# A change to a kernel

A Trainium2 kernel in raw Bass for eight cores. Each change is traced through the code before it is run; then its result is given, and at the end why.

## The inputs

From the reference program:

~~~python
D_MODEL = 1024
BATCH = 8
SEQ = 2048
DEPTH = 1
GDN_HEADS = 8
GDN_HEAD_DIM = 128
GDN_WIDTH = GDN_HEADS * GDN_HEAD_DIM
GDN_CONV = 4
CHUNK = 64
CONV_WIDTH = 1024
SHORT_CONV = 3
MIX_WIDTH = GDN_WIDTH + CONV_WIDTH
EPS = 1e-6
PROJ_SPLITS = (
    3 * GDN_WIDTH,
    GDN_WIDTH,
    GDN_HEADS,
    GDN_HEADS,
    CONV_WIDTH,
    CONV_WIDTH,
    CONV_WIDTH,
    CONV_WIDTH,
)
PROJ_WIDTH = sum(PROJ_SPLITS)
def setup_inputs(seed: int = 0) -> dict:
    key = jax.random.key(seed)
    ks = jax.random.split(key, 12)
    f32 = jnp.float32
    x = jax.random.normal(ks[0], (BATCH, SEQ, D_MODEL), f32)
    norm_in_w = 1.0 + 0.02 * jax.random.normal(ks[1], (DEPTH, D_MODEL), f32)
    w_in = jax.random.normal(ks[2], (DEPTH, D_MODEL, PROJ_WIDTH), f32) * D_MODEL ** -0.5
    conv_qkv_w = jax.random.normal(ks[3], (DEPTH, GDN_CONV, 3 * GDN_WIDTH), f32) * GDN_CONV ** -0.5
    A_log = jnp.log(jax.random.uniform(ks[4], (DEPTH, GDN_HEADS), f32, minval=1.0, maxval=16.0))
    dt = jnp.exp(jax.random.uniform(ks[5], (DEPTH, GDN_HEADS), f32,
                                    minval=math.log(1e-3), maxval=math.log(1e-1)))
    dt_bias = dt + jnp.log(-jnp.expm1(-dt))
    gdn_norm_w = 1.0 + 0.02 * jax.random.normal(ks[6], (DEPTH, GDN_HEAD_DIM), f32)
    conv_w = jax.random.normal(ks[7], (DEPTH, SHORT_CONV, CONV_WIDTH), f32) * SHORT_CONV ** -0.5
    conv_b = 0.01 * jax.random.normal(ks[8], (DEPTH, CONV_WIDTH), f32)
    w_out = jax.random.normal(ks[9], (DEPTH, MIX_WIDTH, D_MODEL), f32) * MIX_WIDTH ** -0.5
    final_norm_w = 1.0 + 0.02 * jax.random.normal(ks[10], (D_MODEL,), f32)
    return {"x": x, "norm_in_w": norm_in_w, "w_in": w_in, "conv_qkv_w": conv_qkv_w,
            "A_log": A_log, "dt_bias": dt_bias, "gdn_norm_w": gdn_norm_w,
            "conv_w": conv_w, "conv_b": conv_b, "w_out": w_out,
            "final_norm_w": final_norm_w}
~~~

## The kernel

This version passes the check below. Parts that the changes do not touch are left out, as marked.

~~~python
import numpy as np
from contextlib import ExitStack
import concourse.bass as bass
import concourse.mybir as mybir
from concourse.bass_utils import run_bass_kernel_spmd
F32 = mybir.dt.float32
BF16 = mybir.dt.bfloat16
F32R = mybir.dt.float32r
AF = mybir.ActivationFunctionType
ALU = mybir.AluOpType
L = 2048
D = 1024
NT = 16
EPS = 1e-6
NEG = -30000.0
NH = 8
NU = NH * 4
NXT = 6
T = 20.0
# ... lines 20 to 23 left out
WINDOW = 23.4
# ... lines 25 to 27 left out
KEYS_AT, SCAN, TILE = 62.2, 64.4, 5.0
NORM_AT, ROOT_AT, OUT_AT = 83.6, 86.7, 88.3
NFILL = 8
# ... lines 31 to 36 stand in the diff
    live = []
    for s in streams:
        at = next(s, None)
        if at is not None:
            live.append([at, len(live), s])
    while live:
        first = min(live, key=lambda e: (e[0], e[1]))
        at = next(first[2], None)
        if at is None:
            live.remove(first)
        else:
            first[0] = at
def bank_table():
# ... lines 50 to 62 left out
        for i, at in INV.items():
            uses.append((o + at, o + at + 1.6, (i, n)))
    for m in range(32):
        for i in range(4):
            at = conv_at(m) + 2.0 * i
            uses.append((at, at + (3.4 if m < NFILL else 8.0), ("c%d" % i, m)))
    for t in range(NT):
        for half in range(2):
            at = T_OUT + 4.0 * (2 * t + half)
# ... lines 72 to 83 left out
class Count:
    def __init__(self, sem):
        self.sem = sem
        self.n = 0
    def up(self, instruction):
        self.n += 1
        instruction.then_inc(self.sem, 1)
        return self.n
    def wait(self, engine):
        engine.wait_ge(self.sem, self.n)
def build_nc():
    nc = bass.Bass("TRN2", target_bir_lowering=False)
    def din(name, shape):
        return nc.dram_tensor(name, list(shape), F32, kind="ExternalInput").ap()
    x_d = din("x", [L, D])
# ... lines 99 to 108 left out
    dtb_d = din("dtb", [1, 8])
    ident_d = din("ident", [128, 128])
    ltri_d = din("ltri", [128, 128])
    mneg_d = din("mneg", [128, 128])
    offm_d = din("offm", [128, 128])
# ... lines 114 to 120 stand in the diff
    esE = ExitStack()
    esG = ExitStack()
    esD = ExitStack()
    def sb(name, shape, dt=F32):
        return es.enter_context(nc.sbuf_tensor("s_" + name, list(shape), dt))
    def sbe(name, shape, dt=F32):
        return esE.enter_context(nc.sbuf_tensor("s_" + name, list(shape), dt))
    def sbg(name, shape, dt=F32):
        return esG.enter_context(nc.sbuf_tensor("s_" + name, list(shape), dt))
    def sbd(name, shape, dt=F32):
        return esD.enter_context(nc.sbuf_tensor("s_" + name, list(shape), dt))
# ... lines 132 to 137 stand in the diff
    identb = sb("identb", [128, 128], BF16)
    ltri = sb("ltri", [128, 128])
    ones = sb("ones", [128, 128])
    onesr = sb("onesr", [128, 128], F32R)
    mneg = sb("mneg", [128, 128])
# ... lines 143 to 146 left out
    cqw = sb("cqw", [128, 96])
    cw = sb("cw", [128, 24])
    cb = sb("cb", [128, 8])
    alog = sb("alog", [128, 8])
    dtb = sb("dtb", [128, 8])
    nexpA = sb("nexpA", [128, 8])
    wsm = sb("wsm", [128, 8, 16], BF16)
    st1 = sb("st1", [128, NT, 4])
    wbuf = [sb(f"wbuf{i}", [128, 8, 512], BF16) for i in range(2)]
    PB = [es.enter_context(nc.psum_tensor(f"p_pb{i}", [128, 512], F32)) for i in range(8)]
    xp = {s: sbd("xp" + s, [128, 515], F32R) for s in "kqv"}
    dg = {s: sbd("dg" + s, [128, 4, 128], F32R) for s in "kqv"}
    Grow = [sbd(f"Grow{i}", [128, 512]) for i in range(2)]
    Dm = [sbd(f"Dm{i}", [128, 512]) for i in range(2)]
# ... lines 161 to 176 stand in the diff
    Vs = sbg("Vs", [128, 3, 4, 128], F32R)
    AQ = sbg("AQ", [128, 4, 4, 128], F32R)
# ... lines 179 to 181 left out
    gc = sbg("gc", [128, 8, NT])
    glb = sbg("glb", [128, 8, NT])
    beta = sbg("beta", [128, 8, NT])
    ec = sbg("ec", [128, 8, NT])
    nec = sbg("nec", [128, 8, NT])
    ed = sbg("ed", [128, 8, NT])
    egl = sbg("egl", [128, 8, NT])
# ... lines 189 to 198 left out
    UV = sbg("UV", [128, 2, 4, 128], F32R)
    W = [sbg(f"W{i}", [128, 4, 128], F32R) for i in range(2)]
# ... lines 201 to 206 stand in the diff
    esG.close()
    esD.close()
    Csb = [sb(f"Csb{i}", [128, 512]) for i in range(2)]
    xp3 = sb("xp3", [128, 514])
    acc3 = [sb(f"acc3{i}", [128, 512]) for i in range(2)]
# ... lines 212 to 221 left out
    id_in, nw_in, c_sp, c_pool = sem("id_in"), sem("nw_in"), sem("c_sp"), sem("c_pool")
    x_in = [sem(f"x_in{i}") for i in range(NXT)]
    w_in = [sem(f"w_in{i}") for i in range(2)]
    wo_in = [sem(f"wo_in{i}") for i in range(4)]
    fn_in = sem("fn_in")
    xr_in = [sem(f"xr_in{i}") for i in range(3)]
    y_out = [sem(f"y_out{i}") for i in range(3)]
    g_out, x_out, uv_out, uv_in = (sem(n) for n in ("g_out", "x_out", "uv_out", "uv_in"))
# ... lines 230 to 239 stand in the diff
    tail_ok, dg_ok = sem("tail_ok"), sem("dg_ok")
    td_ok, dm_ok, ec_ok, qc_ok, nk_ok, pk_ok, sk_ok, xoff_ok, uvb_ok, uv_ok, s0_ok, o2_ok, q2_ok, rn_ok, mix_ok = (
        sem(n) for n in ("td_ok", "dm_ok", "ec_ok", "qc_ok", "nk_ok", "pk_ok", "sk_ok", "xoff_ok", "uvb_ok", "uv_ok", "s0_ok",
                         "o2_ok", "q2_ok", "rn_ok", "mix_ok"))
    xp30_ok, conv_ok, acc3_ok, mixc_ok, sq3_ok, ms3_ok, rs3_ok, y_ok = (
        sem(n) for n in ("xp30_ok", "conv_ok", "acc3_ok", "mixc_ok", "sq3_ok", "ms3_ok", "rs3_ok", "y_ok"))
    own_act, own_dve, own_pool = sem("own_act"), sem("own_dve"), sem("own_pool")
    N_SP = 16 * 11
    N_POOL = 16
    def blk(tb):
        return slice(tb * 512, (tb + 1) * 512)
    def tok(t):
        return slice(t * 128, (t + 1) * 128)
# ... lines 253 to 284 left out
            wait_chain_read(h, k - 1, 3, 1)
    with nc.Block() as block:
# ... lines 287 to 293 stand in the diff
            for out, in_ in ((ltri[:], ltri_d), (mneg[:], mneg_d), (offm[:], offm_d), (diagm[:], diagm_d),
                             (id16[:].rearrange("p a b -> p (a b)"), id16_d), (gnw[:], gnw_d), (cqw[:], cqw_d), (cw[:], cw_d),
# ... lines 296 to 314 stand in the diff
                wait_read(sp, ("G0", n))
                wait_read(sp, ("G1", n))
                rows = bass.AP(scr_x.tensor, s * 66048, [[128, 128], [16512, 4], [1, 128]])
                sp.dma_start(out=rows, in_=Xf[:].bitcast(F32)).then_inc(x_out, 16)
                yield T * n + 18.8
                if n >= 2:
                    sp.wait_ge(uvb_ok, n - 1)
                sp.wait_ge(x_out, 16 * (n + 1))
                diag = bass.AP(scr_x.tensor, s * 66048, [[16 * 128 + 16, 32], [128, 16], [1, 16]])
                sp.dma_start(out=Xb[s][:], in_=diag).then_inc(xb_in[s], 16)
                yield T * n + BACK + 0.6
                sp.wait_ge(uvb_ok, n + 1)
                sp.dma_start(out=scr_uv[s], in_=UVb[s][:].rearrange("p a u b -> p (a u b)")).then_inc(uv_out, 16)
                yield T * n + BACK + 2.0
                sp.wait_ge(uv_out, 16 * (n + 1))
                if n:
# ... lines 331 to 337 stand in the diff
                sp.dma_start(out=xr[t][:], in_=x_d[tok(t), :]).then_inc(xr_in[t], 16)
            for t in range(NT):
                if t + 2 < NT:
                    if t + 2 >= 3:
                        wait_read(sp, ("o0", t - 1))
                        wait_read(sp, ("o1", t - 1))
                    sp.dma_start(out=xr[(t + 2) % 3][:], in_=x_d[tok(t + 2), :]).then_inc(xr_in[(t + 2) % 3], 16)
                sp.wait_ge(y_ok, t + 1)
                sp.dma_start(out=y_d[tok(t), :], in_=yt[t % 3][:]).then_inc(y_out[t % 3], 16)
            for i in range(3):
                sp.wait_ge(y_out[i], 16 * len(range(i, NT, 3)))
        @block.gpsimd
        def _(pool):
            own = Count(own_pool)
            pool.dma_start(out=wsm[:], in_=wsm_d.rearrange("(c p) n -> p c n", p=128)).then_inc(c_pool, 16)
            pool.memset(ones[:], 1.0).then_inc(ones_ok, 1)
            def load_w(n, quarter):
                if quarter == 0 and 2 <= n <= NH + 1:
                    wait_full(pool, ("Z", 4 * (n - 2) + 3))
                elif quarter == 0 and n > NH + 1:
                    wait_full(pool, ("c3", 4 * (n - 2 - NH) + 3))
                c = slice(2 * quarter, 2 * quarter + 2)
                pool.dma_start(out=wbuf[n % 2][:, c, :], in_=wsg_d[n].rearrange("(c p) n -> p c n", p=128)[:, c, :]).then_inc(
                    w_in[n % 2], 16)
            def taps(hd, s):
                g = "qkv".index(s) * 8 + hd
                for j in range(4):
                    i = pool.tensor_scalar(out=dg[s][:, j, :], in0=ident[:], scalar1=cqw[:, j * 24 + g:j * 24 + g + 1],
                                           scalar2=1.0, op0=ALU.mult, op1=ALU.mult)
                i.then_inc(dg_ok, 1)
            def heads(n):
                for s in "kqv":
# ... lines 370 to 373 left out
                    if n % 4 == 3:
                        pool.memset(xp[s][:, 0:3].bitcast(F32), 0.0).then_inc(tail_ok, 1)
# ... lines 376 to 378 left out
            def weights(n):
                yield T * n + WEIGHTS
                load_w(n // 4 + 1, n % 4)
            def gram(n):
# ... lines 383 to 387 left out
            def parts(n):
# ... lines 389 to 401 left out
                for i in range(15, 0, -1):
                    yield T * n + SOLVE + (16 - i)
                    own.wait(pool)
                    own.up(pool.tensor_tensor(out=tw[:, 0:i, i:16], in0=x[:, 0:i, i:i + 1].to_broadcast([32, i, 16 - i]),
                                              in1=u[:, i:i + 1, i:16].to_broadcast([32, i, 16 - i]), op=ALU.mult))
                    own.wait(pool)
# ... lines 408 to 410 left out
                own.wait(pool)
                pool.tensor_copy(out=UVb[n % 2][:, :, 1, :], in_=u.rearrange("p a b -> p b a")).then_inc(uvb_ok, 1)
            def decayed(n):
# ... lines 414 to 417 left out
                    pool.wait_ge(full[7], n - 2)
                pool.tensor_tensor(out=qc[n % 3][:], in0=kq[:, 2 + n % 4, :].bitcast(F32), in1=Ec[:],
# ... lines 420 to 430 stand in the diff
                    pool.wait_ge(mix_ok, NU)
                pool.dma_start(out=wo[:, q4 * 4:(q4 + 1) * 4, :],
                               in_=wout_d.rearrange("(g p) n -> p g n", p=128)[:, q4 * 4:(q4 + 1) * 4, :]).then_inc(
                    wo_in[q4], 16)
            def conv(m):
                c, tb = divmod(m, 4)
                a = m % 2
                if tb == 0:
                    yield conv_at(m) + 0.4
                    if m == 0:
                        wait_full(pool, ("Cv", NU - 1))
                    else:
                        pool.wait_ge(acc3_ok, m)
                    pool.memset(xp3[:, 0:2], 0.0).then_inc(xp30_ok, 1)
                    if c + 1 < 8:
                        for quarter in range(4):
                            load_w(NH + c + 1, quarter)
                yield conv_at(m) + 7.9
                wait_read(pool, ("c2", m))
                pool.wait_ge(acc3_ok, m + 1)
                own.up(pool.tensor_tensor(out=acc3[a][:], in0=Bsb[a][:], in1=acc3[a][:], op=ALU.mult))
                yield conv_at(m) + 8.7
# ... lines 453 to 465 stand in the diff
                    pe.wait_ge(hTd_ok, t - 1)
# ... lines 467 to 492 stand in the diff
                col = {"q": 0, "k": 128, "v": 256}
                def projection(s):
                    key = ("P" + s, n)
                    for c in range(8):
                        yield T * n + PROJ[s] + 0.4 * c
# ... lines 498 to 503 stand in the diff
                    filled(key, i)
                def conv(s):
                    key = ("C" + s, n)
                    for j in range(4):
                        yield T * n + CONV[s] + 0.55 * j
                        if j == 0:
                            pe.wait_ge(dg_ok, 3 * hd + "kqv".index(s) + 1)
                            pe.wait_ge(tail_ok, 3 * n + "kqv".index(s) + 1)
                            wait_read(pe, ("P" + s, n))
                            wait_free(pe, key)
                        i = pe.matmul(bank(key)[:, :], lhsT=dg[s][:, j, :], rhs=xp[s][:, j:j + 512], start=(j == 0), stop=(j == 3))
                    filled(key, i)
# ... lines 516 to 528 left out
            def gram(n):
# ... lines 530 to 556 left out
            def invert(n):
# ... lines 558 to 592 left out
            def scan(n):
                r = n % 4
                for j in range(4):
                    t = 4 * r + j
                    s = Sst[t % 2]
                    at = T * n + SCAN + TILE * j
# ... lines 599 to 609 left out
                    pe.matmul(PB[b][:, 0:128], lhsT=Wk[:, j, :], rhs=s[:], start=False, stop=True).then_inc(full[b], 1)
# ... lines 611 to 614 left out
                    pe.matmul(PB[b][:, 0:128], lhsT=Ks[r][:, j, :], rhs=yv[j % 2][:], start=True, stop=True).then_inc(full[b], 1)
                    yield at + 2.5
                    if j == 0:
# ... lines 618 to 623 stand in the diff
            def norms(n):
                yield T * n + NORM_AT
# ... lines 626 to 633 left out
            def conv_block(m):
                c, tb = divmod(m, 4)
                g = NH + c
                for i4, col in enumerate((128, 256, 0, 384)):
                    key = ("c%d" % i4, m)
                    for ch in range(8):
                        yield conv_at(m) + 2.0 * i4 + 0.25 * ch
                        if ch == 0:
                            if tb == 0 and i4 == 0:
                                pe.wait_ge(w_in[g % 2], 64 * (g // 2 + 1))
                            wait_free(pe, key)
# ... lines 645 to 651 stand in the diff
                    pe.wait_ge(mix_ok, NU)
                if t % 4 == 0:
                    pe.wait_ge(mixc_ok, 28 + t // 4 + 1)
                for half in range(2):
                    key = ("o%d" % half, t)
                    wait_free(pe, key)
                    for g in range(16):
                        if t == 0 and half == 0 and g % 4 == 0:
                            pe.wait_ge(wo_in[g // 4], 16)
                        i = pe.matmul(bank(key)[:, :], lhsT=mixT[:, g, tok(t)] if g < 8 else mixC[g - 8][:, tok(t)], rhs=wo[:, g, half * 512:(half + 1) * 512],
                                      start=(g == 0), stop=(g == 15))
                    filled(key, i)
# ... lines 664 to 712 stand in the diff
                def shifted(s):
                    wait_full(act, ("P" + s, n))
                    if n:
                        act.wait_ge(tail_ok, 3 * n + "kqv".index(s) + 1)
                    taken(("P" + s, n), act.copy(out=xp[s][:, 3:515], in_=bank(("P" + s, n))[:, :]))
# ... lines 718 to 744 left out
            def window(n):
                yield T * n + WINDOW if n >= 0 else 12.0
                h = slice(4 * (n % 4), 4 * (n % 4) + 4)
                if n >= 0:
                    act.wait_ge(nk_ok, 4 * (n + 1))
                    own.up(act.activation(out=sk[:, h], in_=nk[:, h], func=AF.Ln, bias=EPS))
                if n + 1 < NU:
                    act.wait_ge(td_ok, n + 2)
                    if n >= 1:
                        wait_read(act, ("G1", n - 1))
                    act.activation(out=Dm[(n + 1) % 2][:], in_=td[:], func=AF.Exp).then_inc(dm_ok, 1)
                yield T * n + WINDOW + 1.6 if n >= 0 else 12.1
                if n >= 0:
                    act.wait_ge(gr_in[n % 2], 16 * (n // 2 + 1))
                    if n:
                        act.wait_ge(qc_ok, n)
                    act.activation(out=Ec[:], in_=Grow[n % 2][:], func=AF.Exp).then_inc(ec_ok, 1)
                    own.wait(act)
                    act.activation(out=sk[:, h], in_=sk[:, h], func=AF.Exp, scale=0.5).then_inc(sk_ok, 1)
            def roots(n):
# ... lines 765 to 771 left out
            def invert(n):
# ... lines 773 to 782 left out
            def scan(n):
                r = n % 4
                for j in range(4):
# ... lines 786 to 793 left out
                    act.mul(out=yv[j % 2][:], in_=PB[b][:, 0:128], mul=pk[:, 4 * r + j:4 * r + j + 1]).then_inc(read[b], 1)
                yield T * n + SCAN + 18.0
                act.wait_ge(full[7], n + 1)
                act.activation(out=o2[:], in_=PB[7][:, :], func=AF.Square, scale=128.0 ** -0.5).then_inc(o2_ok, 1)
            def squares(n):
                yield T * n + SCAN + 7.6
                if n:
                    wait_full(act, ("N", n - 1))
                act.activation(out=q2[:], in_=kq[:, 2 + n % 4, :].bitcast(F32), func=AF.Square, scale=(128.0 * EPS) ** 0.5).then_inc(q2_ok, 1)
            def conv(m):
                a = m % 2
                for key, at, dst, func in ((("c0", m), 2.2, Csb, AF.Copy), (("c2", m), 6.2, Bsb, AF.Copy), (("c3", m), 8.2, szc, AF.Silu)):
                    yield conv_at(m) + at
                    if m == 0:
                        wait_read(act, ("G1", NU - 1))
                    wait_full(act, key)
                    if m >= 2:
                        act.wait_ge(mixc_ok, m - 1)
                    if func == AF.Copy:
# ... lines 813 to 819 stand in the diff
                wait_read(act, ("o1", t))
                act.activation(out=junk3[:], in_=rr[t % 2][:], func=AF.Square, accum_out=st3[:, t, 0:1]).then_inc(sq3_ok, 1)
                act.wait_ge(ms3_ok, t + 1)
                own.up(act.activation(out=st3[:, t, 2:3], in_=st3[:, t, 1:2], func=AF.Ln))
                own.wait(act)
                act.activation(out=st3[:, t, 3:4], in_=st3[:, t, 2:3], func=AF.Exp, scale=-0.5).then_inc(rs3_ok, 1)
        @block.vector
        def _(dve):
            own = Count(own_dve)
            dve.wait_ge(id_in, 16)
            dve.tensor_copy(out=identb[:], in_=ident[:]).then_inc(idb_ok, 1)
# ... lines 831 to 881 stand in the diff
                dve.tensor_tensor(out=Ks[r][:], in0=bank(key)[:, :].rearrange("p (t n) -> p t n", t=4),
                                  in1=ed[:, hd, h].unsqueeze(2).to_broadcast([128, 4, 128]), op=ALU.mult)
# ... lines 884 to 887 left out
                for half in range(2):
# ... lines 889 to 893 left out
                    for jj in range(2):
                        c = 4 * r + 2 * half + jj
                        dve.scalar_tensor_tensor(
                            out=Xf[:, 2 * half + jj, :], in0=bank(("G%d" % half, n))[:, jj * 256:jj * 256 + 128], scalar=1.0, in1=ident[:],
                            op0=ALU.mult, op1=ALU.mult, accum_out=nk[:, c:c + 1]).then_inc(nk_ok, 1)
# ... lines 899 to 926 left out
                taken(key, dve.tensor_tensor(out=Vs[:, n % 3, :, :], in0=bank(key)[:, :].rearrange("p (t n) -> p t n", t=4),
# ... lines 928 to 934 stand in the diff
                if n >= 5:
                    dve.wait_ge(mix_ok, n - 4)
                for j in range(4):
                    i = dve.scalar_tensor_tensor(out=td[:, tok(j)], in0=Grow[n % 2][:, tok(j)],
                                                 scalar=gc[:, hd, 4 * tg + j:4 * tg + j + 1], in1=mneg[:], op0=ALU.subtract,
                                                 op1=ALU.add)
                i.then_inc(td_ok, 1)
            def spread(n):
                for u in (1, 0):
# ... lines 944 to 947 left out
                    dve.tensor_tensor(out=UV[:, u, :, :].rearrange("p t (b n) -> p t b n", b=8),
                                      in0=UVc[:, :, u, :].unsqueeze(2).to_broadcast([128, 4, 8, 16]),
                                      in1=diagm[:].rearrange("p (b n) -> p b n", b=8).unsqueeze(1).to_broadcast([128, 4, 8, 16]),
                                      op=ALU.mult).then_inc(uv_ok, 1)
            def invert(n):
# ... lines 953 to 962 left out
            def scan(n):
                hd, r = divmod(n, 4)
                h = slice(4 * r, 4 * r + 4)
                for j in range(4):
                    t = 4 * r + j
                    at = T * n + SCAN + TILE * j
# ... lines 969 to 985 left out
            def conv(m):
                c, tb = divmod(m, 4)
                a = m % 2
                key = ("c1", m)
                yield conv_at(m) + 4.4
                wait_full(dve, key)
                wait_read(dve, ("c0", m))
                if tb == 0:
                    dve.wait_ge(xp30_ok, c + 1)
                else:
                    dve.wait_ge(acc3_ok, m)
                taken(key, dve.tensor_tensor(out=xp3[:, 2:514], in0=bank(key)[:, :], in1=Csb[a][:], op=ALU.mult))
                yield conv_at(m) + 5.2
                wait_read(dve, key)
                if m >= 2:
                    dve.wait_ge(mixc_ok, m - 1)
                taps_done = Count(conv_ok)
                taps_done.n = 3 * m
                taps_done.up(dve.tensor_scalar(out=acc3[a][:], in0=xp3[:, 2:514], scalar1=cw[:, 16 + c:17 + c], scalar2=cb[:, c:c + 1],
                                               op0=ALU.mult, op1=ALU.add))
                for j in (1, 0):
                    yield conv_at(m) + 6.6 - 0.7 * j
                    taps_done.wait(dve)
                    taps_done.up(dve.scalar_tensor_tensor(out=acc3[a][:], in0=xp3[:, j:j + 512], scalar=cw[:, j * 8 + c:j * 8 + c + 1],
                                                          in1=acc3[a][:], op0=ALU.mult, op1=ALU.add))
# ... lines 1011 to 1017 stand in the diff
                for half in range(2):
                    key = ("o%d" % half, t)
                    h5 = slice(half * 512, (half + 1) * 512)
                    wait_full(dve, key)
                    taken(key, dve.tensor_tensor(out=rr[t % 2][:, h5], in0=bank(key)[:, :], in1=xr[t % 3][:, h5], op=ALU.add))
                dve.wait_ge(sq3_ok, t + 1)
                dve.tensor_scalar(out=st3[:, t, 1:2], in0=st3[:, t, 0:1], scalar1=1.0 / D, scalar2=EPS, op0=ALU.mult,
                                  op1=ALU.add).then_inc(ms3_ok, 1)
# ... lines 1026 to 1028 left out
                dve.scalar_tensor_tensor(out=yt[t % 3][:], in0=rr[t % 2][:], scalar=st3[:, t, 3:4], in1=fnwb[:], op0=ALU.mult,
                                         op1=ALU.mult).then_inc(y_ok, 1)
# ... lines 1031 to 1033 left out
def _host_layout(inputs):
# ... lines 1035 to 1037 left out
    for hd in range(8):
# ... lines 1039 to 1044 left out
    wsm = np.ascontiguousarray(w_in[:, 4096:4112])
# ... lines 1046 to 1049 left out
    ident = np.eye(128, dtype=f)
    ltri = (i[:, None] <= i[None, :]).astype(f)
# ... lines 1052 to 1055 left out
    common = dict(
# ... lines 1057 to 1061 left out
        alog=np.asarray(inputs["A_log"], dtype=f).reshape(1, 8),
        dtb=np.asarray(inputs["dt_bias"], dtype=f).reshape(1, 8),
        ident=ident, ltri=ltri, mneg=mneg, offm=offm, diagm=diagm, id16=id16,
# ... lines 1065 to 1075 left out
~~~

## The check

Each version is built for the chip and then run in the instruction-level simulator with its race detector on. The run must end, and the outputs must be finite and agree with the reference within bounds. A version can fail by a data race, a semaphore race, a deadlock, NaN or inf, wrong values, a read of memory that it has not written, or a refusal by the build. The simulator fills memory that was never written with NaN and refuses most reads of bytes that still belong to an earlier tile.

## Change 1, to the kernel above

~~~diff
--- before.py
+++ after.py
@@ -31,6 +31,10 @@
 T_FILL = NU * T + 4.0
 T_CONV = NU * T + 92.0
 T_OUT = T_CONV + (32 - NFILL) * 8.0 + 10.0
+def FIRST(t):
+    return 3.4 * t - 16.0
+def DECAY(b):
+    return FIRST(4 * b + 3) + 6.0
 def conv_at(m):
     return T_FILL + 8.0 * m if m < NFILL else T_CONV + 8.0 * (m - NFILL)
 def play(*streams):
@@ -114,7 +118,7 @@
     diagm_d = din("diagm", [128, 128])
     id16_d = din("id16", [32, 256])
     y_d = nc.dram_tensor("y", [L, D], F32, kind="ExternalOutput").ap()
-    scr_g = nc.dram_tensor("scr_g", [NU, 512], F32, kind="Internal").ap()
+    scr_g = nc.dram_tensor("scr_g", [4, 8, 512], F32, kind="Internal").ap()
     scr_x = nc.dram_tensor("scr_x", [2, 4, 129 * 128], F32, kind="Internal").ap()
     scr_uv = nc.dram_tensor("scr_uv", [2, 32, 512], F32, kind="Internal").ap()
     es = ExitStack()
@@ -132,6 +136,10 @@
     def sem(name):
         return es.enter_context(nc.semaphore(name))
     hT = sb("hT", [128, 8, L], BF16)
+    xt = [sbe(f"xt{i}", [128, D]) for i in range(NXT)]
+    nwb = sbe("nwb", [128, D])
+    hb = [sbe(f"hb{i}", [128, D], BF16) for i in range(2)]
+    esE.close()
     mixT = sb("mixT", [128, 8, L], BF16)
     ident = sb("ident", [128, 128])
     identr = sb("identr", [128, 128], F32R)
@@ -161,16 +169,6 @@
     Xf = sbd("Xf", [128, 4, 128], F32R)
     vT = sbd("vT", [128, 512], F32R)
     Ec = sbd("Ec", [128, 512])
-    xt = [sbe(f"xt{i}", [128, D]) for i in range(NXT)]
-    nwb = sbe("nwb", [128, D])
-    hb = [sbe(f"hb{i}", [128, D], BF16) for i in range(2)]
-    junk = sbe("junk", [128, D], BF16)
-    bg = sbe("bg", [128, NT, 16])
-    tmpa = sbe("tmpa", [128, 8, NT])
-    tmpb = sbe("tmpb", [128, 8, NT])
-    g3 = sbe("g3", [128, 8, NT])
-    gT = sbe("gT", [128, 128])
-    esE.close()
     kq = sbg("kq", [128, 6, 512], F32R)
     Kc = [sbg(f"Kc{i}", [128, 4, 128], F32R) for i in range(3)]
     Wk = sbg("Wk", [128, 4, 128], F32R)
@@ -201,6 +199,14 @@
     Ks = [sbg(f"Ks{i}", [128, 4, 128], F32R) for i in range(4)]
     yv = [sbg(f"yv{i}", [128, 128], F32R) for i in range(2)]
     Sst = [sbg(f"S{i}", [128, 128], F32R) for i in range(2)]
+    junk = sbe("junk", [128, D], BF16)
+    bg = sbe("bg", [128, NT, 16])
+    tmpa = sbe("tmpa", [128, 4, 8, 4])
+    tmpb = sbe("tmpb", [128, 4, 8, 4])
+    g3 = sbe("g3", [128, 4, 8, 4])
+    gT = sbe("gT", [32, 128])
+    gcb = sbe("gcb", [128, 32])
+    esE.close()
     o2 = sbg("o2", [128, 512], F32R)
     q2 = sbg("q2", [128, 512], F32R)
     og = sbg("og", [128, 512])
@@ -230,10 +236,10 @@
     xb_in = [sem(f"xb_in{i}") for i in range(2)]
     gr_in = [sem(f"gr_in{i}") for i in range(2)]
     idb_ok, idr_ok, ones_ok, onesr_ok, ea_ok = (sem(n) for n in ("idb_ok", "idr_ok", "ones_ok", "onesr_ok", "ea_ok"))
-    sq1_ok, ms1_ok, rs1_ok, hb_ok, hp_full, hTa_ok, hTd_ok = (
-        sem(n) for n in ("sq1_ok", "ms1_ok", "rs1_ok", "hb_ok", "hp_full", "hTa_ok", "hTd_ok"))
-    bg_mm, bg_ok, beta_ok, dt_ok, sp_ok, g3_ok, gc_mm, gc_ok, gt_mm, gt_ok, ec_all, nec_ok, dl_ok, ed_all = (
-        sem(n) for n in ("bg_mm", "bg_ok", "beta_ok", "dt_ok", "sp_ok", "g3_ok", "gc_mm", "gc_ok", "gt_mm", "gt_ok",
+    sq1_ok, rs1_ok, hb_ok, hp_full, hTa_ok, hTd_ok = (
+        sem(n) for n in ("sq1_ok", "rs1_ok", "hb_ok", "hp_full", "hTa_ok", "hTd_ok"))
+    bg_mm, bg_ok, beta_ok, dt_ok, sp_ok, g3_ok, gc_mm, gc_ok, gcs_ok, gt_mm, gt_ok, ec_all, nec_ok, dl_ok, ed_all = (
+        sem(n) for n in ("bg_mm", "bg_ok", "beta_ok", "dt_ok", "sp_ok", "g3_ok", "gc_mm", "gc_ok", "gcs_ok", "gt_mm", "gt_ok",
                          "ec_all", "nec_ok", "dl_ok", "ed_all"))
     full = [sem(f"b{i}_full") for i in range(8)]
     read = [sem(f"b{i}_read") for i in range(8)]
@@ -287,7 +293,7 @@
         @block.sync
         def _(sp):
             sp.dma_start(out=ident[:], in_=ident_d).then_inc(id_in, 16)
-            for t in range(NXT):
+            for t in range(4):
                 sp.dma_start(out=xt[t][:], in_=x_d[tok(t), :]).then_inc(x_in[t], 16)
                 if t == 0:
                     sp.dma_start(out=nwb[:], in_=nw_d.partition_broadcast(128)).then_inc(nw_in, 16)
@@ -296,19 +302,25 @@
                              (cb[:], cb_d), (alog[:], alog_d.partition_broadcast(128)),
                              (dtb[:], dtb_d.partition_broadcast(128))):
                 sp.dma_start(out=out, in_=in_).then_inc(c_sp, 16)
-            for t in range(NXT, NT):
+            for t in range(4, NXT):
+                sp.dma_start(out=xt[t][:], in_=x_d[tok(t), :]).then_inc(x_in[t], 16)
+            def tile(t):
+                yield FIRST(t - NXT) + 2.8
                 sp.wait_ge(hb_ok, t - NXT + 1)
                 sp.dma_start(out=xt[t % NXT][:], in_=x_d[tok(t), :]).then_inc(x_in[t % NXT], 16)
-            sp.wait_ge(gt_ok, 1)
-            sp.dma_start(out=scr_g.rearrange("n (t k) -> (n t) k", t=4), in_=gT[:]).then_inc(g_out, 16)
-            sp.wait_ge(g_out, 16)
+            def decays_out(b):
+                yield DECAY(b) + 5.2
+                sp.wait_ge(gt_ok, b + 1)
+                sp.dma_start(out=scr_g[b].rearrange("n (t k) -> (n t) k", t=4), in_=gT[:]).then_inc(g_out, 16)
             def decay_rows(n):
+                hd, b = divmod(n, 4)
+                at = T * (n - 2) + WINDOW + 1.0
+                yield max(at, DECAY(b) + 7.0) if hd == 0 else at
                 if n >= 2:
-                    yield T * (n - 2) + WINDOW + 1.0
                     sp.wait_ge(ec_ok, n - 1)
-                else:
-                    yield T * (n - 3)
-                sp.dma_start(out=Grow[n % 2][:], in_=scr_g[n:n + 1, :].partition_broadcast(128)).then_inc(gr_in[n % 2], 16)
+                if hd == 0:
+                    sp.wait_ge(g_out, 16 * (b + 1))
+                sp.dma_start(out=Grow[n % 2][:], in_=scr_g[b, hd:hd + 1, :].partition_broadcast(128)).then_inc(gr_in[n % 2], 16)
             def blocks(n):
                 s = n % 2
                 yield T * n + 16.8
@@ -331,7 +343,8 @@
                     sp.wait_ge(uv_ok, 2 * n)
                 rows = bass.AP(scr_uv.tensor, s * 16384, [[32, 128], [4096, 4], [1, 32]])
                 sp.dma_start(out=UVc[:].rearrange("p t u b -> p t (u b)"), in_=rows).then_inc(uv_in, 16)
-            play(*[f(n) for n in range(NU) for f in (decay_rows, blocks)])
+            play(*[tile(t) for t in range(NXT, NT)], *[decays_out(b) for b in range(4)],
+                 *[f(n) for n in range(NU) for f in (decay_rows, blocks)])
             sp.wait_ge(mix_ok, NU)
             sp.dma_start(out=fnwb[:], in_=fnw_d.partition_broadcast(128)).then_inc(fn_in, 16)
             for t in range(2):
@@ -420,11 +433,21 @@
                                    op=ALU.mult).then_inc(qc_ok, 1)
             for quarter in range(4):
                 load_w(0, quarter)
-            pool.wait_ge(c_sp, N_SP)
-            pool.wait_ge(id_in, 16)
-            for s in "kqv":
-                taps(0, s)
-                pool.memset(xp[s][:, 0:3].bitcast(F32), 0.0).then_inc(tail_ok, 1)
+            def roots_in(t):
+                yield FIRST(t) + 1.2
+                pool.wait_ge(sq1_ok, t + 1)
+                own.up(pool.tensor_scalar(out=st1[:, t, 1:2], in0=st1[:, t, 0:1], scalar1=1.0 / D, scalar2=EPS, op0=ALU.mult,
+                                          op1=ALU.add))
+                own.wait(pool)
+                pool.tensor_scalar(out=st1[:, t, 3:4], in0=st1[:, t, 1:2], scalar1=-0.5, scalar2=None, op0=ALU.pow).then_inc(rs1_ok, 1)
+            def first_taps():
+                pool.wait_ge(id_in, 16)
+                for i, s in enumerate("kqv"):
+                    yield -4.0 + 3.4 * i
+                    if i == 0:
+                        pool.wait_ge(c_sp, N_SP)
+                    taps(0, s)
+                    pool.memset(xp[s][:, 0:3].bitcast(F32), 0.0).then_inc(tail_ok, 1)
             def wo_load(q4):
                 yield conv_at(8 + 4 * q4) + 0.5
                 if q4 == 0:
@@ -453,13 +476,15 @@
                 wait_read(pool, ("c3", m))
                 own.wait(pool)
                 pool.tensor_tensor(out=mixC[c][:, blk(tb)], in0=acc3[a][:], in1=szc[a][:], op=ALU.mult).then_inc(mixc_ok, 1)
-            play(*[wo_load(q4) for q4 in range(4)], *[f(n) for n in range(NU) for f in (heads, weights, gram, parts, decayed)],
+            play(first_taps(), *[roots_in(t) for t in range(NT)], *[wo_load(q4) for q4 in range(4)], *[f(n) for n in range(NU) for f in (heads, weights, gram, parts, decayed)],
                  *[conv(m) for m in range(32)])
         @block.tensor
         def _(pe):
             pe.wait_ge(idb_ok, 1)
-            for t in range(NT):
-                pv = PB[t % 2][:, :].bitcast(BF16)
+            pe.wait_ge(idr_ok, 1)
+            def turn(t):
+                yield FIRST(t) + 3.4
+                pv = PB[5 + t % 2][:, :].bitcast(BF16)
                 pe.wait_ge(hb_ok, t + 1)
                 if t >= 2:
                     pe.wait_ge(hTa_ok, t - 1)
@@ -467,26 +492,35 @@
                 for c in range(8):
                     i = pe.transpose(out=pv[:, tok(c)], in_=hb[t % 2][:, tok(c)], identity=identb[:])
                 i.then_inc(hp_full, 1)
-            pe.wait_ge(c_pool, N_POOL)
-            for t in range(NT):
-                pe.wait_ge(hTa_ok, t + 1)
-                pe.wait_ge(hTd_ok, t + 1)
-                for c in range(8):
-                    i = pe.matmul(PB[5][:, t * 16:(t + 1) * 16], lhsT=hT[:, c, tok(t)], rhs=wsm[:, c, :],
-                                  start=(c == 0), stop=(c == 7))
-            i.then_inc(bg_mm, 1)
-            pe.wait_ge(idr_ok, 1)
-            def decays():
-                g3f = g3[:].rearrange("p h t -> p (h t)")
-                yield 3.0
-                pe.wait_ge(c_sp, N_SP)
-                pe.wait_ge(ones_ok, 1)
-                pe.wait_ge(g3_ok, 8)
-                pe.matmul(PB[6][:, 0:128], lhsT=ltri[:], rhs=g3f, start=True, stop=True)
-                pe.matmul(PB[6][:, 128:256], lhsT=ones[:], rhs=g3f, start=True, stop=True).then_inc(gc_mm, 1)
-                yield 6.0
-                pe.wait_ge(gc_ok, 2)
-                pe.transpose(out=PB[7][:, 0:128], in_=gc[:].rearrange("p h t -> p (h t)"), identity=ident[:]).then_inc(gt_mm, 1)
+            def decays(b):
+                for j in range(4):
+                    t = 4 * b + j
+                    yield DECAY(b) + 0.1 * j
+                    if t == 0:
+                        pe.wait_ge(c_pool, N_POOL)
+                    if b and j == 0:
+                        pe.wait_ge(bg_ok, b)
+                    pe.wait_ge(hTa_ok, t + 1)
+                    pe.wait_ge(hTd_ok, t + 1)
+                    for c in range(8):
+                        i = pe.matmul(PB[7][:, j * 16:(j + 1) * 16], lhsT=hT[:, c, tok(t)], rhs=wsm[:, c, :],
+                                      start=(c == 0), stop=(c == 7))
+                i.then_inc(bg_mm, 1)
+                yield DECAY(b) + 3.2
+                if b == 0:
+                    pe.wait_ge(c_sp, N_SP)
+                    pe.wait_ge(ones_ok, 1)
+                else:
+                    pe.wait_ge(gc_ok, 2 * b)
+                pe.wait_ge(g3_ok, b + 1)
+                g3f = g3[:, b, :, :].rearrange("p h t -> p (h t)")
+                pe.matmul(PB[7][:, 64:96], lhsT=ltri[:], rhs=g3f, start=True, stop=True)
+                pe.matmul(PB[7][:, 96:128], lhsT=ones[:], rhs=g3f, start=True, stop=True).then_inc(gc_mm, 1)
+                yield DECAY(b) + 4.3
+                pe.wait_ge(gc_ok, 2 * b + 2)
+                if b:
+                    pe.wait_ge(gt_ok, b)
+                pe.transpose(out=PB[7][0:32, 128:256], in_=gcb[:], identity=ident[:]).then_inc(gt_mm, 1)
             def project(n):
                 hd, tb = divmod(n, 4)
                 w = wbuf[hd % 2]
@@ -498,6 +532,9 @@
                         if c == 0:
                             if s == "k" and tb == 0:
                                 pe.wait_ge(w_in[hd % 2], 64 * (hd // 2 + 1))
+                            if s == "k" and hd == 0:
+                                pe.wait_ge(hTa_ok, 4 * tb + 4)
+                                pe.wait_ge(hTd_ok, 4 * tb + 4)
                             wait_free(pe, key)
                         i = pe.matmul(bank(key)[:, :], lhsT=w[:, c, col[s]:col[s] + 128], rhs=hT[:, c, blk(tb)],
                                       start=(c == 0), stop=(c == 7))
@@ -618,6 +655,8 @@
                         pe.wait_ge(qc_ok, n + 1)
                         if n:
                             pe.wait_ge(read[7], n)
+                        else:
+                            pe.wait_ge(gt_ok, 4)
                     pe.matmul(PB[7][:, tok(j)], lhsT=s[:], rhs=qc[n % 3][:, tok(j)], start=True, stop=False)
                     i = pe.matmul(PB[7][:, tok(j)], lhsT=yv[j % 2][:], rhs=AQ[:, r, j, :], start=False, stop=True)
                 i.then_inc(full[7], 1)
@@ -645,7 +684,8 @@
                         i = pe.matmul(bank(key)[:, :], lhsT=wbuf[g % 2][:, ch, col:col + 128], rhs=hT[:, ch, blk(tb)],
                                       start=(ch == 0), stop=(ch == 7))
                     filled(key, i)
-            play(decays(), *[f(n) for n in range(NU) for f in (project, gram, invert, scan, norms)],
+            play(*[turn(t) for t in range(NT)], *[decays(b) for b in range(4)],
+                 *[f(n) for n in range(NU) for f in (project, gram, invert, scan, norms)],
                  *[conv_block(m) for m in range(32)])
             for t in range(NT):
                 if t == 0:
@@ -664,49 +704,50 @@
         @block.scalar
         def _(act):
             own = Count(own_act)
-            def squares(t):
+            def tile(t):
+                yield FIRST(t)
                 act.wait_ge(x_in[t % NXT], 16 * (t // NXT + 1))
                 act.activation(out=junk[:], in_=xt[t % NXT][:], func=AF.Square, accum_out=st1[:, t, 0:1]).then_inc(sq1_ok, 1)
-                act.wait_ge(ms1_ok, t + 1)
-                own.up(act.activation(out=st1[:, t, 2:3], in_=st1[:, t, 1:2], func=AF.Ln))
-                own.wait(act)
-                act.activation(out=st1[:, t, 3:4], in_=st1[:, t, 2:3], func=AF.Exp, scale=-0.5).then_inc(rs1_ok, 1)
-            def turned_in(t):
-                pv = PB[t % 2][:, :].bitcast(BF16).rearrange("p (c n) -> p c n", c=8)
+                yield FIRST(t) + 4.6
+                pv = PB[5 + t % 2][:, :].bitcast(BF16).rearrange("p (c n) -> p c n", c=8)
                 act.wait_ge(hp_full, t + 1)
                 act.copy(out=hT[:, 0:4, tok(t)], in_=pv[:, 0:4, :]).then_inc(hTa_ok, 1)
-            squares(0)
-            squares(1)
-            for t in range(NT):
-                if t + 2 < NT:
-                    squares(t + 2)
-                if t >= 1:
-                    turned_in(t - 1)
-            turned_in(NT - 1)
-            act.wait_ge(c_sp, N_SP)
-            act.activation(out=nexpA[:], in_=alog[:], func=AF.Exp).then_inc(ea_ok, 1)
-            act.wait_ge(bg_mm, 1)
-            act.copy(out=bg[:].rearrange("p t n -> p (t n)"), in_=PB[5][:, 0:256]).then_inc(bg_ok, 1)
-            act.wait_ge(dt_ok, 8)
-            own.up(act.activation(out=tmpb[:], in_=tmpb[:], func=AF.Exp))
-            own.wait(act)
-            act.activation(out=tmpb[:], in_=tmpb[:], func=AF.Ln, bias=1.0).then_inc(sp_ok, 1)
-            act.wait_ge(bg_ok, 1)
-            own.up(act.activation(out=tmpa[:], in_=bg[:, :, 0:8].rearrange("p t h -> p h t"), func=AF.Exp, scale=-1.0))
-            own.wait(act)
-            own.up(act.activation(out=tmpa[:], in_=tmpa[:], func=AF.Ln, bias=1.0))
-            own.wait(act)
-            act.activation(out=beta[:], in_=tmpa[:], func=AF.Exp, scale=-1.0).then_inc(beta_ok, 1)
-            act.wait_ge(gc_mm, 1)
-            act.copy(out=gc[:].rearrange("p h t -> p (h t)"), in_=PB[6][:, 0:128]).then_inc(gc_ok, 1)
-            act.copy(out=glb[:].rearrange("p h t -> p (h t)"), in_=PB[6][:, 128:256]).then_inc(gc_ok, 1)
-            act.wait_ge(gc_ok, 2)
-            act.activation(out=ec[:], in_=gc[:], func=AF.Exp).then_inc(ec_all, 1)
-            act.activation(out=egl[:], in_=glb[:], func=AF.Exp).then_inc(ec_all, 1)
-            act.wait_ge(gt_mm, 1)
-            act.copy(out=gT[:], in_=PB[7][:, 0:128]).then_inc(gt_ok, 1)
-            act.wait_ge(dl_ok, 1)
-            act.activation(out=ed[:], in_=ed[:], func=AF.Exp).then_inc(ed_all, 1)
+            def decays(b):
+                h = slice(4 * b, 4 * b + 4)
+                yield DECAY(b) + 0.8
+                if b == 0:
+                    act.wait_ge(c_sp, N_SP)
+                    act.activation(out=nexpA[:], in_=alog[:], func=AF.Exp).then_inc(ea_ok, 1)
+                act.wait_ge(bg_mm, b + 1)
+                act.copy(out=bg[:, h, :].rearrange("p t n -> p (t n)"), in_=PB[7][:, 0:64]).then_inc(bg_ok, 1)
+                yield DECAY(b) + 1.8
+                act.wait_ge(dt_ok, b + 1)
+                own.up(act.activation(out=tmpb[:, b, :, :], in_=tmpb[:, b, :, :], func=AF.Exp))
+                own.wait(act)
+                act.activation(out=tmpb[:, b, :, :], in_=tmpb[:, b, :, :], func=AF.Ln, bias=1.0).then_inc(sp_ok, 1)
+                act.wait_ge(bg_ok, b + 1)
+                own.up(act.activation(out=tmpa[:, b, :, :], in_=bg[:, h, 0:8].rearrange("p t h -> p h t"), func=AF.Exp, scale=-1.0))
+                own.wait(act)
+                own.up(act.activation(out=tmpa[:, b, :, :], in_=tmpa[:, b, :, :], func=AF.Ln, bias=1.0))
+                own.wait(act)
+                act.activation(out=beta[:, :, h], in_=tmpa[:, b, :, :], func=AF.Exp, scale=-1.0).then_inc(beta_ok, 1)
+                yield DECAY(b) + 3.8
+                act.wait_ge(gc_mm, b + 1)
+                if b:
+                    act.wait_ge(gt_mm, b)
+                act.copy(out=gcb[:], in_=PB[7][:, 64:96]).then_inc(gc_ok, 1)
+                act.copy(out=glb[:, :, h], in_=PB[7][:, 96:128].rearrange("p (h t) -> p h t", h=8)).then_inc(gc_ok, 1)
+                act.wait_ge(gc_ok, 2 * b + 2)
+                act.copy(out=gc[:, :, h], in_=gcb[:].rearrange("p (h t) -> p h t", h=8)).then_inc(gcs_ok, 1)
+                act.activation(out=ec[:, :, h], in_=gcb[:].rearrange("p (h t) -> p h t", h=8), func=AF.Exp).then_inc(ec_all, 1)
+                act.activation(out=egl[:, :, h], in_=glb[:, :, h], func=AF.Exp).then_inc(ec_all, 1)
+                yield DECAY(b) + 4.9
+                act.wait_ge(gt_mm, b + 1)
+                if b:
+                    act.wait_ge(g_out, 16 * b)
+                act.copy(out=gT[:], in_=PB[7][0:32, 128:256]).then_inc(gt_ok, 1)
+                act.wait_ge(dl_ok, b + 1)
+                act.activation(out=ed[:, :, h], in_=ed[:, :, h], func=AF.Exp).then_inc(ed_all, 1)
             def project(n):
                 r = n % 4
                 k = n % 2
@@ -813,7 +854,7 @@
                         taken(key, act.copy(out=dst[a][:], in_=bank(key)[:, :]))
                     else:
                         taken(key, act.activation(out=dst[a][:], in_=bank(key)[:, :], func=func))
-            play(*[window(n) for n in range(-1, NU)], *[f(n) for n in range(NU) for f in (project, invert, scan, squares, roots)],
+            play(*[tile(t) for t in range(NT)], *[decays(b) for b in range(4)], *[window(n) for n in range(-1, NU)], *[f(n) for n in range(NU) for f in (project, invert, scan, squares, roots)],
                  *[conv(m) for m in range(32)])
             for t in range(NT):
                 wait_read(act, ("o0", t))
@@ -831,51 +872,47 @@
             dve.tensor_copy(out=identr[:], in_=ident[:]).then_inc(idr_ok, 1)
             dve.wait_ge(ones_ok, 1)
             dve.tensor_copy(out=onesr[:], in_=ones[:]).then_inc(onesr_ok, 1)
-            def squares(t):
-                dve.wait_ge(sq1_ok, t + 1)
-                dve.tensor_scalar(out=st1[:, t, 1:2], in0=st1[:, t, 0:1], scalar1=1.0 / D, scalar2=EPS, op0=ALU.mult,
-                                  op1=ALU.add).then_inc(ms1_ok, 1)
-            def turned_in(t):
-                pv = PB[t % 2][:, :].bitcast(BF16).rearrange("p (c n) -> p c n", c=8)
-                dve.wait_ge(hTa_ok, t + 1)
-                dve.tensor_copy(out=hT[:, 4:8, tok(t)], in_=pv[:, 4:8, :]).then_inc(hTd_ok, 1)
-            squares(0)
-            squares(1)
-            dve.wait_ge(nw_in, 16)
-            for t in range(NT):
-                if t + 2 < NT:
-                    squares(t + 2)
+            def tile(t):
+                yield FIRST(t) + 2.2
+                if t == 0:
+                    dve.wait_ge(nw_in, 16)
                 dve.wait_ge(rs1_ok, t + 1)
                 if t >= 2:
                     dve.wait_ge(hp_full, t - 1)
                 dve.scalar_tensor_tensor(out=hb[t % 2][:], in0=xt[t % NXT][:], scalar=st1[:, t, 3:4], in1=nwb[:], op0=ALU.mult,
                                          op1=ALU.mult).then_inc(hb_ok, 1)
-                if t >= 1:
-                    turned_in(t - 1)
-            turned_in(NT - 1)
-            dve.wait_ge(ea_ok, 1)
-            own.up(dve.tensor_scalar(out=nexpA[:], in0=nexpA[:], scalar1=-1.0, scalar2=None, op0=ALU.mult))
-            dve.wait_ge(bg_ok, 1)
-            for hd in range(8):
-                dve.tensor_scalar(out=tmpb[:, hd, :], in0=bg[:, :, 8 + hd], scalar1=dtb[:, hd:hd + 1], scalar2=None,
-                                  op0=ALU.add).then_inc(dt_ok, 1)
-            dve.wait_ge(sp_ok, 1)
-            own.wait(dve)
-            for hd in range(8):
-                dve.tensor_scalar(out=g3[:, hd, :], in0=tmpb[:, hd, :], scalar1=nexpA[:, hd:hd + 1], scalar2=None,
-                                  op0=ALU.mult).then_inc(g3_ok, 1)
-            dve.wait_ge(gc_ok, 2)
-            dve.tensor_tensor(out=ed[:], in0=glb[:], in1=gc[:], op=ALU.subtract).then_inc(dl_ok, 1)
-            dve.wait_ge(ec_all, 2)
-            dve.tensor_scalar(out=nec[:], in0=ec[:], scalar1=-1.0, scalar2=None, op0=ALU.mult).then_inc(nec_ok, 1)
-            dve.wait_ge(ed_all, 1)
-            dve.wait_ge(beta_ok, 1)
-            dve.wait_ge(nec_ok, 1)
+                yield FIRST(t) + 5.2
+                pv = PB[5 + t % 2][:, :].bitcast(BF16).rearrange("p (c n) -> p c n", c=8)
+                dve.wait_ge(hTa_ok, t + 1)
+                dve.tensor_copy(out=hT[:, 4:8, tok(t)], in_=pv[:, 4:8, :]).then_inc(hTd_ok, 1)
+            def decays(b):
+                h = slice(4 * b, 4 * b + 4)
+                yield DECAY(b) + 1.3
+                if b == 0:
+                    dve.wait_ge(ea_ok, 1)
+                    own.up(dve.tensor_scalar(out=nexpA[:], in0=nexpA[:], scalar1=-1.0, scalar2=None, op0=ALU.mult))
+                dve.wait_ge(bg_ok, b + 1)
+                dve.tensor_tensor(out=tmpb[:, b, :, :], in0=bg[:, h, 8:16].rearrange("p t h -> p h t"),
+                                  in1=dtb[:].unsqueeze(2).to_broadcast([128, 8, 4]), op=ALU.add).then_inc(dt_ok, 1)
+                yield DECAY(b) + 2.8
+                dve.wait_ge(sp_ok, b + 1)
+                own.wait(dve)
+                dve.tensor_tensor(out=g3[:, b, :, :], in0=tmpb[:, b, :, :], in1=nexpA[:].unsqueeze(2).to_broadcast([128, 8, 4]),
+                                  op=ALU.mult).then_inc(g3_ok, 1)
+                yield DECAY(b) + 4.6
+                dve.wait_ge(gcs_ok, b + 1)
+                dve.tensor_tensor(out=ed[:, :, h], in0=glb[:, :, h], in1=gc[:, :, h], op=ALU.subtract).then_inc(dl_ok, 1)
+                dve.wait_ge(ec_all, 2 * b + 2)
+                dve.tensor_scalar(out=nec[:, :, h], in0=ec[:, :, h], scalar1=-1.0, scalar2=None, op0=ALU.mult).then_inc(nec_ok, 1)
             def gram(n):
                 hd, r = divmod(n, 4)
                 h = slice(4 * r, 4 * r + 4)
                 yield T * n + TURN_K + 0.9
                 key = ("KT", n)
+                if hd == 0:
+                    dve.wait_ge(ed_all, n + 1)
+                    dve.wait_ge(beta_ok, n + 1)
+                    dve.wait_ge(nec_ok, n + 1)
                 wait_full(dve, key)
                 if n >= 4:
                     wait_chain_full(dve, n - 4, 3, 1)
@@ -928,7 +965,8 @@
                                              in1=sk[:, h].unsqueeze(2).to_broadcast([128, 4, 128]), op=ALU.mult))
             def decay_matrix(n):
                 hd, tg = divmod(n, 4)
-                yield T * (n - 1) + 11.4
+                at = T * (n - 1) + 11.4
+                yield max(at, DECAY(tg) + 9.4) if hd == 0 else at
                 dve.wait_ge(gr_in[n % 2], 16 * (n // 2 + 1))
                 if n:
                     dve.wait_ge(dm_ok, n)
@@ -1011,7 +1049,7 @@
                 yield conv_at(m) + 7.2
                 taps_done.wait(dve)
                 dve.tensor_copy(out=xp3[:, 0:2], in_=xp3[:, 512:514]).then_inc(acc3_ok, 1)
-            play(*[f(n) for n in range(NU) for f in (gram, decay_matrix, spread, invert, scan)], *[conv(m) for m in range(32)])
+            play(*[tile(t) for t in range(NT)], *[decays(b) for b in range(4)], *[f(n) for n in range(NU) for f in (gram, decay_matrix, spread, invert, scan)], *[conv(m) for m in range(32)])
             dve.wait_ge(fn_in, 16)
             for t in range(NT):
                 dve.wait_ge(xr_in[t % 3], 16 * (t // 3 + 1))
~~~

### Trace

1. The diff in order.
 - Helpers: `FIRST(t)=3.4t-16`, `DECAY(b)=FIRST(4b+3)+6`, giving 0.2, 13.8, 27.4, 41.0.
 - `scr_g` becomes [4,8,512].
 - `xt`, `nwb`, `hb` move between `hT` and `mixT`; `junk`, `bg`, `tmpa`, `tmpb`, `g3`, `gT`, `gcb` move in front of `o2`, `q2`, `og`.
 - Semaphores: `ms1_ok` goes, `gcs_ok` comes.
 - SP: 4 early loads, then constants, then 2 loads; `tile`, `decays_out` and a retimed `decay_rows` enter `play`.
 - Pool: `roots_in` with `ALU.pow`; `first_taps`.
 - PE: `turn` on PB[5], PB[6]; `decays(b)` on PB[7]; hT waits in `project`; `gt_ok` wait in `scan`.
 - ACT and DVE: `tile(t)` and `decays(b)` inside `play`; DVE `gram` gets waits and `decay_matrix` is retimed.

2. Space. `xt` 6·4096 + `nwb` 4096 + `hb` 2·2048 = 32768 bytes, and `mixT` is 8·2048·2 = 32768. The second group is 2048+1024+3·512+512+128 = 5248, under the 6144 of `o2`, `q2`, `og`. Both groups lie under later tensors, so the peak does not grow. `esE` closes before the next allocation each time, so stack order holds.

3. Does a `mixT` write hit live `xt` or `hb`? Unit 0's output is timed at 88.3. The last `turn(15)` is at FIRST(15)+3.4 = 38.4, ahead of unit 0's `norms` at 83.6 on the PE queue. `turn(15)` waits `hb_ok` 16, which follows the DVE read of `xt` and `nwb`, which follows `rs1_ok`, then `sq1_ok`, then `x_in`. The Trainium skill's tensor engine page says matmuls start and complete in program order, so an output that depends on that PE work is later than every read. The mix-writing line itself is left out; its times and the PE chain close this as far as printed.

4. The second overlay. `o2` (on `junk`) is written by ACT at 82.4; by then ACT has waited `hp_full` 16, which follows `sq1_ok` 16. `q2` (on `bg`, `tmpa`, `tmpb`) is written by ACT at 72.0, after ACT waited `gc_mm` 4, which needs `g3_ok` 4 and so DVE's reads of `bg` and `tmpb`. The last read of `tmpa` is ACT's own, and ACT's later wait on `gc_ok` 8, raised by its own later copies, covers it. `og` covers `g3`, `gT`, `gcb`. Its writer is left out, but it comes after the scan. SP waits `g_out` 64 before `decay_rows(3)`, hence `gr_in[1]` 32, then DVE at 51.4 (`td_ok` 4), then ACT at 63.4. The gT DMA read is therefore ordered before the scan output is handled.

5. SP loads. `xt[t%6]` is rewritten after `hb_ok >= t-5`: t=6 waits 1, t=10 waits 5, t=15 waits 10. Each reused `x_in` slot was already waited by ACT before that `hb_ok`, so two DMAs never fill one count.

6. `g_out` is shared by four DMAs. The ACT copy into `gT` for b waits `g_out >= 16*b`, and DMA b waits `gt_ok` b+1, so only one is in flight. For b=0 there is no predecessor. Layout: `gcb` column h·4+t becomes partition h·4+t, and `"n (t k) -> (n t) k"` stores that at `scr_g[b,h,t*128+k]`; `decay_rows` reads `scr_g[b, hd:hd+1]` with `divmod(n,4)`. The index agrees.

7. Tile pipeline, deadlock test. Per tile: ACT 0, Pool 1.2, DVE 2.2, SP reload 2.8, PE 3.4, ACT 4.6, DVE 5.2 after FIRST(t). Each wait's producer has an earlier time, also across tiles: `hb` t waits `hp_full` t-1, PE time FIRST(t)-3.4+3.4; `turn(t)` waits `hTa_ok` t-1, ACT FIRST(t-2)+4.6. No cycle.

8. Decay pipeline. PE +0 to 0.3, ACT 0.8, DVE 1.3, ACT 1.8, DVE 2.8, PE 3.2, ACT 3.8, PE 4.3, DVE 4.6, ACT 4.9, SP 5.2, SP rows 7.0, DVE `decay_matrix` 9.4. For n=0..3, `decay_rows` is at 7.2, 20.8, 34.4, 48.0 and `decay_matrix` at 9.6, 23.2, 36.8, 51.4; `window` consumes `td_ok` 1..4 at 12.0, 23.4, 43.4, 63.4. The nearest is 23.2 before 23.4. `ec_ok` 1 (25.0) precedes 34.4; `ec_ok` 2 (45.0) precedes 48.0. From n=4 the old time rules. No cycle.

9. DVE `gram(0)` waits `ed_all` 1 at `TURN_K+0.9`. ACT gives it at 5.1, needing DVE's `dl_ok` at 4.8; if `TURN_K+0.9` were below 4.8 this would deadlock. `TURN_K` is left out. It follows the k projection (eight steps of 0.4) and a conv (four of 0.55), so 5.4 units of PE work precede it. For n=1, 2, 3 the wait is at 20, 40, 60 plus that, while the producers end at 18.7, 32.3, 45.9.

10. `project(0)` waits `hTa_ok` 4 and `hTd_ok` 4, made at -1.2 and -0.6; `turn(3)` is on PE at -2.4. `PROJ` is left out; a start at or after -2.4 is safe. For tb=3, `turn(15)` at 38.4 is well before 60. Heads above 0 come after these waits on the same queue.

11. PSUM turns. Banks 5, 6: DVE waits ACT's `hTa_ok` before its own read, and PE rewrites after ACT's and DVE's counts (`hTd_ok, t - 1`). Does a unit key use banks 5 or 6 before 40? The bank table is left out. PE `decays(3)` waits `hTa_ok` 16 and `hTd_ok` 16 at 41.3, so scans from 64.4 are safe; whether earlier keys stay off those banks is not visible.

12. PB[7] collision. Could PE's bg matmuls for b run while ACT still copies `PB[7][0:32, 128:256]` of b-1? The first matmul group waits `bg_ok` b, which does not cover it. However `turn(4b+3)` stands earlier on PE and waits `hb_ok` 4b+4, hence `sq1_ok` 4b+4, whose ACT instruction is at FIRST(4b)+10.2, after the gT copy at FIRST(4b)+7.5. ACT is strict FIFO, so the copy has finished. Within one b, `gc_ok` 2b+2 guards the transpose and `g3_ok` the gc matmuls. The first output accumulation in `scan` waits `gt_ok` 4.

13. Removed waits: with `ms1_ok` gone, ACT writes `junk` for tile 1 (-12.6) before any wait that implies tile 0's Square has finished (-11.4). Is that a race? Both are full-width writes on ACT, nothing reads `junk`, and the page states a strict FIFO queue. The skill's VectorE page's warning about missing fences concerns read-after-write. The detector's treatment of two writes on one queue is not shown, so this remains a risk.

14. Read-after-write on one engine: Pool has `own.wait(pool)` between the two `st1` operations; ACT waits `gc_ok` before reading `gcb` and `glb`; DVE waits `own` before reading `nexpA`. The rewrite of `gcb` for b waits `gt_mm` b, and its ACT readers' `ec_all` was waited by DVE before the `dt_ok` that ACT has passed.

15. Operands. Pool touches only SBUF. `pow` with -0.5 gives the rsqrt that Ln and Exp gave; the Trainium skill does not say whether Pool takes it. The transposed output is [32,128] from [128,32]. `dtb` and `nexpA` broadcasts match [128,8,4]. `dtb` is written before `ea_ok`, since ACT waited `c_sp` first.

16. `first_taps` at -4.0, -0.6, 2.8 keeps k, q, v order, so `tail_ok` and `dg_ok` counts 1, 2, 3 match `conv`. The yields of `heads(0)` are left out, but follow the k convolution.

17. Weighing: the riskiest new accesses are the `mixT`-over-`hb` overlay, closed by `turn(15)` preceding `norms(0)` on PE, and PB[7] reuse, closed by `pe.wait_ge(hb_ok, t + 1)`. What remains is the `junk` rewrite, the unseen bank table and `pow`. No certain fault was found; the forecast is a pass.

Verdict before the run: it passes the check (chance of passing: 70 in 100).

### Result

The version was refused by the build.

~~~text
AssertionError: tensor_scalar on nc.gpsimd: op0=pow and op1=bypass must each be one of bypass, add, subtract, mult, max, min, is_equal, is_gt, is_ge, is_le, is_lt, the Pool engine's TENSOR_SCALAR op set (neuron-cc: NCC_IXCG966 "Instruction engine check failed (Pool)"; a bit-vector op pair is a Vector-engine-only form there, NCC_IBIR766). not_equal and the bit-vector ops run on nc.vector.tensor_scalar; divide, pow, mod and abs_max on neither engine's tensor_scalar
  line 362, in build_nc: @block.gpsimd
  line 479, in _: play(first_taps(), *[roots_in(t) for t in range(NT)], *[wo_load(q4) for q4 in range(4)], *[f(n) for n in range(NU) for f in (heads, weights, gram, parts, decayed)],
  line 48, in play: at = next(first[2], None)
  line 442, in roots_in: pool.tensor_scalar(out=st1[:, t, 3:4], in0=st1[:, t, 1:2], scalar1=-0.5, scalar2=None, op0=ALU.pow).then_inc(rs1_ok, 1)
~~~

## Trying a fix

Step 15 left open whether Pool takes `pow`; for its `tensor_scalar` the build answers no. In `roots_in`, added by the change, `op0=ALU.pow` lies outside Pool's TENSOR_SCALAR set, and Vector refuses it too. ACT's `Ln` and `Exp` can supply the root; Pool keeps its mean. No other printed `pow` appears.

~~~diff
--- before.py
+++ after.py
@@ -237,6 +237,6 @@
     gr_in = [sem(f"gr_in{i}") for i in range(2)]
     idb_ok, idr_ok, ones_ok, onesr_ok, ea_ok = (sem(n) for n in ("idb_ok", "idr_ok", "ones_ok", "onesr_ok", "ea_ok"))
-    sq1_ok, rs1_ok, hb_ok, hp_full, hTa_ok, hTd_ok = (
-        sem(n) for n in ("sq1_ok", "rs1_ok", "hb_ok", "hp_full", "hTa_ok", "hTd_ok"))
+    sq1_ok, ms1_ok, rs1_ok, hb_ok, hp_full, hTa_ok, hTd_ok = (
+        sem(n) for n in ("sq1_ok", "ms1_ok", "rs1_ok", "hb_ok", "hp_full", "hTa_ok", "hTd_ok"))
     bg_mm, bg_ok, beta_ok, dt_ok, sp_ok, g3_ok, gc_mm, gc_ok, gcs_ok, gt_mm, gt_ok, ec_all, nec_ok, dl_ok, ed_all = (
         sem(n) for n in ("bg_mm", "bg_ok", "beta_ok", "dt_ok", "sp_ok", "g3_ok", "gc_mm", "gc_ok", "gcs_ok", "gt_mm", "gt_ok",
@@ -437,8 +437,6 @@
                 yield FIRST(t) + 1.2
                 pool.wait_ge(sq1_ok, t + 1)
-                own.up(pool.tensor_scalar(out=st1[:, t, 1:2], in0=st1[:, t, 0:1], scalar1=1.0 / D, scalar2=EPS, op0=ALU.mult,
-                                          op1=ALU.add))
-                own.wait(pool)
-                pool.tensor_scalar(out=st1[:, t, 3:4], in0=st1[:, t, 1:2], scalar1=-0.5, scalar2=None, op0=ALU.pow).then_inc(rs1_ok, 1)
+                pool.tensor_scalar(out=st1[:, t, 1:2], in0=st1[:, t, 0:1], scalar1=1.0 / D, scalar2=EPS, op0=ALU.mult,
+                                   op1=ALU.add).then_inc(ms1_ok, 1)
             def first_taps():
                 pool.wait_ge(id_in, 16)
@@ -709,4 +707,9 @@
                 act.wait_ge(x_in[t % NXT], 16 * (t // NXT + 1))
                 act.activation(out=junk[:], in_=xt[t % NXT][:], func=AF.Square, accum_out=st1[:, t, 0:1]).then_inc(sq1_ok, 1)
+                yield FIRST(t) + 1.6
+                act.wait_ge(ms1_ok, t + 1)
+                own.up(act.activation(out=st1[:, t, 2:3], in_=st1[:, t, 1:2], func=AF.Ln))
+                own.wait(act)
+                act.activation(out=st1[:, t, 3:4], in_=st1[:, t, 2:3], func=AF.Exp, scale=-0.5).then_inc(rs1_ok, 1)
                 yield FIRST(t) + 4.6
                 pv = PB[5 + t % 2][:, :].bitcast(BF16).rearrange("p (c n) -> p c n", c=8)
~~~

The kernel before the change built the same `Ln` and `Exp` pair. Pool's count at 1.2 precedes ACT's wait at 1.6 and DVE's at 2.2 after `FIRST(t)`, so no cycle forms. That wait also orders the next write of `junk`, the risk of step 13. One semaphore is added. The left-out bank table and times, such as `PROJ` and `TURN_K`, may still hide a fault in the early units. Chance of passing: 77 in 100.

The patched version passed the check.

The run confirms that the build accepts the `Ln` and `Exp` pair on ACT and that the check passes; the patched version was not run on a chip. The patch cures the fault. It gives up the root's move to Pool, so each tile adds two ACT instructions and two waits, while Pool keeps the mean. The order it adds on `junk` was not tested alone, and no other printed place needs mending.

## Why change 1 failed

What decides is which operations an engine's instruction accepts, and the list comes from the build's message. With `scalar2=None` the second operation is bypass, which is listed, so the first operation alone is refused. Before the change Vector ran `ALU.mult` with `ALU.add` on `st1` and ScalarE formed the root, so no line asked for the refused operation.

On a chip. The build refuses this version, so no program exists and nothing reaches a chip.

The trace in hindsight. Step 15 met the deciding line and passed over it. The arithmetic was checked, `pow` with -0.5 against Ln and Exp, but the operation's legality on Pool was left open, and step 17 still forecast a pass with `pow` among the remainders. The printed code gave a warning: the removed lines formed the root with `AF.Ln` and `AF.Exp` on ScalarE, and every Pool `tensor_scalar` printed besides this one uses `ALU.mult` or `ALU.add`.

Step 13 left the `junk` rewrite as a risk. In the patched version ACT waits for `ms1_ok` at `t + 1`, which Pool raises only after its wait on `sq1_ok`, before the next tile's Square. That closes the open point; whether the failing version would have been reported there was not run.

Step 7 gives the wrong time for the `hp_full` wait. The line `dve.wait_ge(hp_full, t - 1)` counts up to `turn(t-2)`, which stands on PE at FIRST(t-2)+3.4, that is FIRST(t)-3.4, and not at "FIRST(t)-3.4+3.4". The producer is still earlier than DVE's FIRST(t)+2.2, so the step's conclusion stands.

To carry over. When a change moves a computation to another engine, check each operation code against what that engine's instruction accepts; an operation such as `ALU.pow` that no other printed `tensor_scalar` on Pool uses is an unresolved build risk, not a pass.
